# A change to a kernel

A Trainium2 kernel in raw Bass. Each change is traced through the code before it is run; then its result is given, and at the end why.

## The inputs

From the reference program:

~~~python
D_MODEL = 1024
BATCH = 1
SEQ = 1024
DEPTH = 1
PLE_DIM = 256
MIX_WIDTH = D_MODEL
POOL_WIDTH = MIX_WIDTH // 2
POOL_WINDOWS = (2, 4, 8, 16)
N_POOL_GROUPS = len(POOL_WINDOWS)
POOL_GROUP = POOL_WIDTH // N_POOL_GROUPS
HEAD_DIM = 64
ATTN_WIDTH = MIX_WIDTH - POOL_WIDTH
N_Q_HEADS = ATTN_WIDTH // HEAD_DIM
N_KV_HEADS = 2
GQA_GROUP = N_Q_HEADS // N_KV_HEADS
KV_WIDTH = N_KV_HEADS * HEAD_DIM
IN_WIDTH = POOL_WIDTH + ATTN_WIDTH + 2 * KV_WIDTH
WINDOW = 128
BLOCK = 128
D_FF = 4 * D_MODEL
LN_EPS = 1e-5
DEEPNORM_ALPHA = (2 * DEPTH) ** 0.25
DEEPNORM_BETA = (8 * DEPTH) ** -0.25
NEG_INF = -1e30
CHUNK = 64
N_PREV_CHUNKS = 8
BAND = (N_PREV_CHUNKS + 1) * CHUNK
H_A = 8
H_B = 8
W_A = H_A * HEAD_DIM
W_B = H_B * HEAD_DIM
W_MIX = W_A + W_B
W_IN = 3 * W_MIX
REL_CLIP = 128
SB_BLOCK = 128
D_FF_2 = 2816
CONV_WIDTH = 3
N_MOD = 6
EPS = 1e-6
_drawn_inputs = setup_inputs
def setup_inputs(seed=0):
    out = dict(first_inputs(seed))
    for name, value in second_inputs(seed + 1).items():
        if name != "x":
            out[name + "_2"] = value
    return out
def setup_inputs(seed=0):
    import zlib
    import numpy as np
    out = dict(_drawn_inputs(seed))
    spreads = {}
    factors = {'attn_sinks': 8.0, 'ln1_b': 2.676, 'b_ple_gate': 8.0, 'conv_b_2': 5.569}
    for name, (base, spread) in spreads.items():
        noise = np.random.default_rng([zlib.crc32(name.encode()), seed]).standard_normal(out[name].shape)
        drawn = base * np.exp(spread * noise) if base else spread * noise
        out[name] = __import__('jax').numpy.asarray(drawn.astype(out[name].dtype))
    for name, factor in factors.items():
        out[name] = (out[name] * factor).astype(out[name].dtype)
    return out
~~~

## The kernel

This version passes the check below. Parts that the changes do not touch are left out, as marked.

~~~python
import concourse.bass as bass
from concourse import mybir
from contextlib import ExitStack
F32 = mybir.dt.float32
F32R = mybir.dt.float32r
I32 = mybir.dt.int32
ALU = mybir.AluOpType
ACT = mybir.ActivationFunctionType
ds = bass.ds
P = 128
D = 1024
S = 1024
KT = D // P
RT = S // P
HB = 512
# ... lines 16 to 22 left out
WA = 5
BIG = 1e30
# ... lines 25 to 50 left out
        per = [at[0] - loads[0], at[1] - loads[1]]
# ... lines 52 to 58 left out
SEG = stream_table()
class Chain:
    def __init__(self, eng, sem):
        self.eng, self.sem, self.base, self.n, self.at = eng, sem, 0, 0, None
    def enter(self, i, per, first=0):
        self.base += self.n - first * per
        self.at, self.per, self.n = i, per, 0
    def leave(self, times):
        assert self.n == self.per, (self.n, self.per)
        self.base, self.at, self.n = self.base + times * self.per, None, 0
    def link(self, ins):
        ins.then_inc(self.sem, 1)
        self.n += 1
        if self.at is None:
            self.eng.wait_ge(self.sem, self.base + self.n)
        else:
            self.eng.wait_ge(self.sem, self.at * self.per + (self.base + self.n))
def build(nc, x, p, w_in, w_pool, pool_scale, attn_sinks, w_out, ln1_g, ln1_b, w_ff1, w_ff2,
# ... lines 77 to 83 left out
    with ctx:
        ctx.enter_context(nc.allow_non_contiguous_dma("per-feature vectors go to partitions"))
        def sem(name):
            return ctx.enter_context(nc.semaphore(name))
        top = [(nc.sbuf_base + 63) // 64 * 64]
# ... lines 89 to 92 left out
        def place(name, shape, dt, at):
            return nc.alloc_sbuf_tensor_at(name, shape, dt, offset=at)
        KB = 1024
        R_T = region(64 * KB)
        R_A = region(32 * KB)
        R_H = region(32 * KB)
        R_M = region(32 * KB)
        R_S = region(20 * KB)
        R_W = region(10 * KB)
        R_B = region(26 * KB + 64)
        def small(name, shape, dt=F32):
            n = 4
            for s_ in shape[1:]:
                n *= s_
            return place(name, shape, dt, region((n + 31) // 32 * 32))
# ... lines 108 to 114 left out
        rows2 = place("rows2", [P, RT, D], F32, R_H)
# ... lines 116 to 127 left out
        att2 = [qkv_set("2a", R_M, R_M + 8 * KB), qkv_set("2b", R_A, R_A + 8 * KB)]
# ... lines 129 to 161 left out
        d_hi = place("d_hi", [P, S], F32R, R_B + 16 * KB)
        d_lo = place("d_lo", [P, S], F32R, R_B + 20 * KB)
        pT1_hi = place("pT1_hi", [P, RT * 2 * P], F32R, R_B + 8 * KB)
        pT1_lo = place("pT1_lo", [P, RT * 2 * P], F32R, R_B + 16 * KB)
        logit1 = place("logit1", [P, 3, 2 * P + 4], F32, R_H)
        prob1 = place("prob1", [P, RING, 2 * P + 4], F32, R_H + 3200)
        NA = WA * P
# ... lines 169 to 176 stand in the diff
        wt_lo = place("wt_lo", [P, 2, HB], F32R, R_B + 18464)
        mix_gate = place("mix_gate", [P, D], F32, R_B + 22560)
        oa_junk = place("oa_junk", [P, HB], F32, R_B + 22560)
# ... lines 180 to 184 left out
        diag = place("diag", [P, 16, P], F32, R_S + 4 * KB)
        wt_hi = place("wt_hi", [P, 2, HB], F32R, R_A + 28 * KB)
        pw = place("pw", [P, 4, P], F32, R_H)
# ... lines 188 to 194 stand in the diff
        ones = small("ones", [P, P])
        modT = small("modT", [P, 48])
        b_ada = small("b_ada", [P, 48])
        c_col = small("c_col", [P, 8])
        c_act = small("c_act", [P, 8])
        pscale = small("pscale", [P, 4])
# ... lines 201 to 209 left out
        sink = small("sink", [P, 8])
# ... lines 211 to 218 left out
        rinv = small("rinv", [P, 16])
        mx = small("mx", [P, 16])
        nmx = small("nmx", [P, 16])
        den = small("den", [P, 16])
        sden = small("sden", [P, 16])
        eps = small("eps", [P, 2])
        ln_cols = small("ln_cols", [P, 32])
        wcnt_i = small("wcnt_i", [P, 16], I32)
        assert top[0] <= nc.sbuf_usable_end, top[0]
        pd = ctx.enter_context(nc.psum_tensor("pd", [P, 2, 2 * HB], F32))
        pt = ctx.enter_context(nc.psum_tensor("pt", [P, 4, HB], F32))
# ... lines 230 to 235 stand in the diff
        tile_done = sem("tile_done")
        m_rows = sem("m_rows")
        t_free = sem("t_free")
# ... lines 239 to 243 left out
        o_head = sem("o_head")
# ... lines 245 to 247 left out
        jb_lo = sem("jb_lo")
# ... lines 249 to 264 left out
        s_done = sem("s_done")
        nm_ready = sem("nm_ready")
        p_ready = sem("p_ready")
        pt_done = sem("pt_done")
        pt_hi_s = sem("pt_hi_s")
        pt_lo_s = sem("pt_lo_s")
        pv_done = sem("pv_done")
# ... lines 272 to 274 left out
        oc_hi = sem("oc_hi")
        oc_lo = sem("oc_lo")
        sink_e = sem("sink_e")
# ... lines 278 to 284 stand in the diff
        g_in = sem("g_in")
        o_done = sem("o_done")
        row_done = sem("row_done")
# ... lines 288 to 316 left out
        ss_done = sem("ss_done")
        sq_done = sem("sq_done")
        diag_rdy = sem("diag_rdy")
# ... lines 320 to 327 stand in the diff
        b_w = sem("b_w")
        b_t = sem("b_t")
# ... lines 330 to 348 left out
        CH = {n: SEG[n]["chunk"] for n in SEG}
# ... lines 350 to 357 left out
        BSTEPS = [(hh, qt, c) for qt in range(8) for c in range(1 + (qt > 3)) for hh in range(2)]
        NB = len(BSTEPS)
        NS = 4 * NB
        def stick_step(z):
            hh, qt, c = BSTEPS[z % NB]
            nt = qt - 3 if c else min(qt + 1, 4)
            return z // NB, hh, qt, c, nt, 0 if c else qt + 1 - nt
        def half_of(z):
            pair, hh, qt = stick_step(z)[:3]
# ... lines 367 to 370 left out
        JOBS2 = [("V", 0), ("V", 1), ("Q", 0), ("Q", 1), ("K", 0), ("K", 1), ("T", 0), ("T", 1)]
        NJ1, NJ2, NL2 = len(JOBS1), len(JOBS2), 6
        def job_plan(jobs, before, steps, total):
            work = [(e, kind, half, k) for e, (kind, half) in enumerate(jobs) if kind != "T" for k in range(KT)]
            parts = [[] for _ in range(total)]
            rest = work[before:]
            for g, w in enumerate(rest):
                parts[g * steps // len(rest)].append(w)
            for e, (kind, half) in enumerate(jobs):
# ... lines 380 to 397 stand in the diff
            seg = SEG[name]
            u, slot, load, t = seg["rows"][c]
            def val(per, base):
                return base if i is None else i * per + base
# ... lines 402 to 408 left out
            else:
                T = TILE[name] + t
# ... lines 411 to 431 left out
        def _(sp):
# ... lines 433 to 482 left out
            for r in range(RT):
# ... lines 484 to 487 left out
                sp.dma_start(acc[:, r, :], x[r * P:(r + 1) * P, :]).then_inc(x_back[r], 16)
            for c in range(6, 8):
                out_unit(c)
            def ff_units(name, i, i0):
                m, t = 0, 0 if name == "ffa" else 3
                for c, (u, slot, _, _) in enumerate(SEG[name]["rows"]):
                    room(name, None if isinstance(i, int) else i, c)
                    sp.sem_inc(loads, 1)
                    if u == "S":
                        sp.dma_start(raw_k(slot, 0, 8), ff1_t[:, :, ds((i * 4 + (4 * i0 + t)) * P, P)])\
                            .then_inc(raw_in[slot], 16)
                        t += 1
                    else:
# ... lines 501 to 510 stand in the diff
                    sp.dma_start(raw_k(slot, 0, 8), gate_t[:, :, ds((i * 2 + c) * P, P)]).then_inc(raw_in[slot], 16)
                    sp.dma_start(raw_k(slot, 8, 10), ple_t[:, :, ds((i * 2 + c) * P, P)]).then_inc(raw_in[slot], 16)
            def in2_load(name, base, i, c):
                _, slot, _, _ = SEG[name]["rows"][c]
                room(name, i, c)
                at = (base + (c + 2) % 3 * 512) // P + c // 3
                sp.dma_start(raw_k(slot, 0, 8), in2_t[:, :, ds((i * 2 + at) * P, P)]).then_inc(raw_in[slot], 16)
            for i in range(SEG["in2a"]["n"]):
                for c in range(SEG["in2a"]["units"]):
                    if (i, c) == (0, 3):
                        sp.wait_ge(back_cp, KT)
                        for r in range(RT):
                            sp.dma_start(x_mid[r * P:(r + 1) * P, :], acc[:, r, :]).then_inc(mid_out, 16)
# ... lines 524 to 563 left out
        def _(pool):
            def split(name, i, c):
# ... lines 566 to 585 left out
                else:
                    T = TILE[name] + t
# ... lines 588 to 602 left out
                pool.tensor_tensor(hi.rearrange("p (k n) -> p k n", n=P), src.rearrange("p (k n) -> p k n", n=P),
                                   ones[:, :].unsqueeze(1).to_broadcast([P, nk, P]), ALU.mult).then_inc(split_hi, 1)
                pool.wait_ge(split_hi, val(seg["units"], g + 1))
                pool.tensor_tensor(lo, src, hi.bitcast(F32), ALU.subtract).then_inc(w_ready, 1)
            g_n = [0]
            def then(ins):
# ... lines 609 to 615 stand in the diff
            then(pool.memset(eps[:, 1:2], RMS_EPS))
            then(pool.iota(wcnt_i[:, :], pattern=[[1, 16]], base=1, channel_multiplier=0))
            then(pool.iota(bias1[:, 0, :].bitcast(I32), pattern=[[1, 2 * P]], base=-P, channel_multiplier=-1))
            pool.wait_ge(gsetup, g_n[0])
# ... lines 620 to 627 stand in the diff
            pool.sem_inc(base_consts, 1)
            split("in", None, 0)
# ... lines 630 to 635 left out
            then(pool.affine_select(out=bias1[:, :, :], in_=bias1[:, :, :], compare_op=ALU.is_ge, fill=-BIG,
                                    base=P, pattern=[[0, 8], [-1, 2 * P]], channel_multiplier=1))
            pool.wait_ge(gsetup, g_n[0])
            pool.affine_select(out=bias1[:, :, :], in_=bias1[:, :, :], compare_op=ALU.is_gt, fill=-BIG,
                               base=0, pattern=[[0, 8], [1, 2 * P]], channel_multiplier=-1).then_inc(consts, 1)
# ... lines 641 to 652 left out
        def _(pe):
            pe.wait_ge(base_consts, 1)
            def passes(out_ap, a_hi, a_lo, b_hi, b_lo, start, stop, check=False):
                pe.matmul(out_ap, a_hi, b_hi, start=start, stop=False, skip_group_check=check)
                pe.matmul(out_ap, a_hi, b_lo, start=False, stop=False, skip_group_check=check)
                return pe.matmul(out_ap, a_lo, b_hi, start=False, stop=stop, skip_group_check=check)
# ... lines 659 to 790 left out
            def jobs2(i, q, part):
                for e, kind, half, k in part:
                    if k == 0 or kind == "T":
                        if kind != "T" and half == 0:
                            pe.wait_ge(w_ready, i * 6 + (UN["in2a"] + 3 * q + e // 2 + 1))
                        if e in (2, 3):
                            pe.wait_ge(jb_hi, i * (2 * NJ2) + (4 * NJ1 + NJ2 * q + e - 1))
                        elif e < 2:
                            pe.wait_ge(jb_lo, i * (2 * NL2) + (4 * NJ1 + NL2 * q + e - 1))
                        else:
                            pe.wait_ge(jb_lo, i * (2 * NL2) + (4 * NJ1 + NL2 * q + e - 3))
                    if kind == "T":
                        for r in range(4):
                            last = pe.transpose(pd[:, 0, half * HB + r * P:half * HB + (r + 1) * P],
                                                v_cols[:, (4 * half + r) * P:(4 * half + r + 1) * P], ident[:, :])
                    else:
# ... lines 807 to 866 stand in the diff
                if t == 5:
                    pool_mix(3)
                elif 1 <= t <= 3:
# ... lines 870 to 876 left out
            def scores1(g):
                j, hh, qt, n = step1(g)
# ... lines 879 to 883 left out
                b, k0 = slice(64 * hh, 64 * hh + 64), (qt + 1 - n) * P
# ... lines 885 to 1090 left out
            for half in range(2):
                pe.wait_ge(jb_hi, 4 * NJ1 + (3 if half else 1))
                for k in range(KT):
                    alone("K", half, k)
            for half in range(2):
                pe.wait_ge(jb_lo, 4 * NJ1 + 3 + half)
                for r in range(4):
# ... lines 1098 to 1123 stand in the diff
                if z0:
                    pe.wait_ge(b_stick, z0)
                if z0 % NB == 0:
                    pe.wait_ge(jb_lo, 4 * NJ1 + NL2 * (4 + pair) + 4)
                k0 = kt0 * P
                o = [pd[:, 1, hh * HB:hh * HB + nt * P] for hh in range(2)]
# ... lines 1130 to 1136 left out
                if c == 0:
                    for hh in range(2):
                        pe.matmul(o[hh][:, (nt - 1) * P:nt * P], ident_r[:, :], drop_r[:, :], start=False, stop=True,
                                  skip_group_check=True).then_inc(b_s, 1)
# ... lines 1141 to 1275 left out
        def _(act):
# ... lines 1277 to 1312 left out
            for t in range(5):
                tile_out(0, 0, t, evac_att)
                if t:
                    act.wait_ge(pool_mm, t)
                    act.activation(ypool[:, t - 1, :], pt[:, 0:2, :].rearrange("p a b -> p (a b)"), ACT.Copy,
                                   scale=pscale[:, t - 1:t]).then_inc(pool_out, 1)
            tile_out(0, 0, 5, evac_att)
            def stick_weight_hi(ends, q):
                for e, kind, half in ends:
                    u = next_unit(q, e) if kind != "T" and half else None
                    if u is not None:
                        hi, _, src, landed, _ = stick_unit(u)
                        act.wait_ge(*landed)
                        if u == 17:
                            act.wait_ge(w_ready, UN["in2a"] + 17)
                        act.activation(hi, src, ACT.Copy).then_inc(split_hi, 1)
            def job_hi(i, n, kv, ends, q, q_slot=0):
                for e, kind, half in ends:
                    act.wait_ge(jb_done, i * (2 * NJ2) + (n + e + 1))
                    src = pd[:, q_slot if kind == "Q" else 0, half * HB:(half + 1) * HB]
                    cols = slice(half * HB, (half + 1) * HB)
                    if kind == "V":
                        act.activation(v_cols[:, cols], src, ACT.Copy).then_inc(jb_hi, 1)
                    elif kind == "T":
                        act.activation(kv["v"][:, 4 * half:4 * half + 4, 0, :, :],
                                       src.rearrange("p (r h c) -> p r h c", h=2, c=64), ACT.Copy).then_inc(jb_hi, 1)
                    elif kind == "Q":
# ... lines 1340 to 1372 stand in the diff
            def beside1(j, s):
                if j < 3:
                    job_hi(0, NJ1 * (j + 1), att1[(j + 1) % 2], ended(PLAN1[1][s]), None)
                elif s < 8 and s % 2 == 0:
                    if s == 0:
                        act.wait_ge(jb_done, 4 * NJ1)
                    act.activation(actT_hi[:, s // 2, :], ypool[:, s // 2, :], ACT.Copy).then_inc(yp_hi, 1)
                elif s in (8, 10, 12):
                    value_hi((s - 8) // 2)
            def exps1(g):
                n, s = step1(g)[3] * P, g % 16
                act.wait_ge(nm_ready, g + 1)
                if g >= RING:
                    act.wait_ge(pt_done, g + 1 - RING)
                act.activation(prob1[:, g % RING, 0:n + 1], logit1[:, g % 3, 0:n + 1], ACT.Exp,
                               bias=nmx[:, s:s + 1], accum_out=den[:, s:s + 1]).then_inc(p_ready, 1)
            def parts1(g):
                qt, n = step1(g)[2:]
# ... lines 1391 to 1394 left out
                c0 = (2 * qt + 1 - n) * P
# ... lines 1396 to 1412 left out
                if g >= 10 and g % 8 == 6:
                    evac1((g - 14) // 8, 1)
            value_hi(3)
# ... lines 1416 to 1421 stand in the diff
            def turned_rows(name, bs, cols):
                for b in bs:
                    job, kt = TPJ[name] + b, b % 8
# ... lines 1425 to 1430 left out
                    if b % 2:
                        act.activation(actT_hi[:, kt, b // 8 * HB:(b // 8 + 1) * HB], pt[:, job % 4, :], ACT.Identity,
                                       bias=bk, scale=gk).then_inc(tp_odd, 1)
            def norm_rows(name, base, cols):
                for r in range(RT):
                    std_of(base + r)
                    act.wait_ge(shift_rdy, base + r + 1)
                    act.activation(acc[:, r, :], acc[:, r, :], ACT.Identity, bias=nmx[:, r:r + 1],
                                   scale=rinv[:, r:r + 1]).then_inc(row_done, 1)
# ... lines 1440 to 1470 left out
            with act.Fori(0, 7) as i:
                ff_tiles(i)
            ff_tiles(7, True)
            weight_hi("gate", 0, 0)
            weight_hi("gate", 0, 1)
# ... lines 1476 to 1483 stand in the diff
                if c >= 2:
                    act.wait_ge(xt_ready, c - 1)
                act.activation(gate_s[:, c % 2, :], pd[:, c % 2, :], ACT.Sigmoid, bias=b_gate[:, c:c + 1])\
# ... lines 1487 to 1539 left out
            def last_root(half):
                act.wait_ge(sq_rows, half + 1)
                act.activation(rms[:, 4 * half:4 * half + 4], pd[:, 0, half * HB:half * HB + 4], ACT.Sqrt,
                               bias=eps[:, 1:2], scale=1.0 / D).then_inc(rms_rows, 1)
# ... lines 1544 to 1553 left out
            last_square(0)
            last_sig(1)
            act.sem_inc(t_free, 1)
# ... lines 1557 to 1583 stand in the diff
                act.wait_ge(b_s, z + 1)
                if z >= 2:
                    act.wait_ge(b_w, z - 1)
                act.activation(keep[:, z % 2, 0:n], x, ACT.Sigmoid, scale=-1.0).then_inc(b_keep, 1)
# ... lines 1588 to 1590 left out
            def turned_hi(z):
# ... lines 1592 to 1595 left out
                act.activation(wt_hi[:, z % 2, 0:n], pt[:, 2 + z % 2, 0:n], ACT.Copy).then_inc(b_wh, 1)
# ... lines 1597 to 1600 left out
            def mixed_hi(b, bank):
                job, half, kt = TPJ["o2"] + b, b // 4 % 2, b // 8 * 4 + b % 4
# ... lines 1603 to 1725 left out
        def _(dve):
# ... lines 1727 to 1773 left out
            def stick_weight_lo(ends, q):
                for e, kind, half in ends:
                    u = next_unit(q, e) if kind != "T" and half else None
                    if u is not None:
                        hi, lo, src, _, n = stick_unit(u)
                        dve.wait_ge(split_hi, n)
                        dve.tensor_tensor(lo, src, hi.bitcast(F32), ALU.subtract).then_inc(w_ready, 1)
            def job_lo(i, n, kv, ends, q, q_slot=0):
                for e, kind, half in ends:
                    if kind == "V":
                        continue
                    dve.wait_ge(jb_hi, i * (2 * NJ2) + (n + e + 1))
                    src = pd[:, q_slot if kind == "Q" else 0, half * HB:(half + 1) * HB]
                    cols = slice(half * HB, (half + 1) * HB)
                    if kind == "Q":
                        hi, lo = kv["q"]
                        dve.scalar_tensor_tensor(out=lo[:, cols], in0=src, scalar=QSCALE, in1=hi[:, cols].bitcast(F32),
                                                 op0=ALU.mult, op1=ALU.subtract).then_inc(jb_lo, 1)
                    elif kind == "K":
                        hi, lo = kv["k"]
                        dve.tensor_tensor(lo[:, cols], src, hi[:, cols].bitcast(F32), ALU.subtract).then_inc(jb_lo, 1)
                    else:
# ... lines 1796 to 1850 stand in the diff
                                  ALU.subtract).then_inc(oc_lo, 1)
            def beside1(j, s):
                if j < 3:
                    job_lo(0, NJ1 * (j + 1), att1[(j + 1) % 2], ended(PLAN1[1][s]), None)
                elif s < 8 and s % 2 == 0:
                    g = s // 2
                    dve.wait_ge(yp_hi, g + 1)
                    dve.tensor_tensor(actT_lo[:, g, :], ypool[:, g, :], actT_hi[:, g, :].bitcast(F32),
                                      ALU.subtract).then_inc(yp_lo, 1)
                elif s in (8, 10, 12):
                    value_lo((s - 8) // 2)
            def top1(g):
                j, hh, qt, n = step1(g)
# ... lines 1864 to 1960 left out
            def ada_step(i, k):
# ... lines 1962 to 1964 left out
                else:
                    dve.wait_ge(ada_used, i * 8 + (k + 2))
                    ins = dve.scalar_tensor_tensor(out=ada_acc[:, :], in0=ada_raw[:, k % 2, :],
# ... lines 1968 to 2083 left out
            row_diag(1)
            for n in range(1, 2 * KT + 1):
                if n < 2 * KT:
# ... lines 2087 to 2107 stand in the diff
                        pt[:, g % 2, :].rearrange("p (r c) -> p r c", c=P))
            def tails(z):
                pair, hh, qt, c, nt, kt0 = stick_step(z)
                f, n, c1 = hh, nt * P, S - (qt + 1 - kt0 - nt) * P
# ... lines 2112 to 2117 left out
                dve.tensor_tensor(w, w, tail[:, f % 2, c1 - n + 1:c1 + 1], ALU.mult).then_inc(b_w, 1)
# ... lines 2119 to 2243 left out
            def up_tiles(i, name, nh, first, f0, last=False):
                at = 0 if i is None else i
                per = 0 if i is None else 8
                for j in range(nh):
                    dve.wait_ge(x_used, at * per + (first + 2 * j))
                    for v in range(2):
# ... lines 2250 to 2257 left out
                        ins = dve.scalar_tensor_tensor(out=y[:, 2:S], in0=u[:, 0:S - 2], scalar=cw[:, 0, ds(f, 1)],
# ... lines 2259 to 2326 left out
~~~

## The check

Each version is built for the chip and then run in the instruction-level simulator with its race detector on. The run must end, and the outputs must be finite and agree with the reference within bounds. A version can fail by a data race, a semaphore race, a deadlock, NaN or inf, wrong values, a read of memory that it has not written, or a refusal by the build. The simulator fills memory that was never written with NaN and refuses most reads of bytes that still belong to an earlier tile.

## Change 1, to the kernel above

~~~diff
--- before.py
+++ after.py
@@ -169,8 +169,7 @@
         prob2 = place("prob2", [P, 2, NA], F32, R_B)
         pT2_hi = place("pT2_hi", [P, 2, NA], F32R, R_B + 5 * KB)
         pT2_lo = place("pT2_lo", [P, 2, NA], F32R, R_B + 10 * KB)
-        bias2 = place("bias2", [P, 2, NA], F32, R_B + 15 * KB)
-        bias_up = place("bias_up", [P, 2, NA], F32, R_B + 20 * KB)
+        bias2 = [place(f"bias2{b}", [P, 2, NA], F32, R_B + (15 + 5 * b) * KB) for b in range(2)]
         stick = place("stick", [P, 3, HB], F32, R_B)
         tail = place("tail", [P, 2, S + 4], F32, R_B + 6 * KB)
         keep = place("keep", [P, 2, HB], F32, R_B + 14368)
@@ -188,7 +187,6 @@
         pwr_hi = place("pwr_hi", [P, 4, P], F32R, R_H + 2 * KB)
         pwr_lo = place("pwr_lo", [P, 4, P], F32R, R_H + 4 * KB)
         ident = small("ident", [P, P])
-        flip = small("flip", [P, P])
         drop = small("drop", [P, P])
         ident_r = small("ident_r", [P, P], F32R)
         drop_r = small("drop_r", [P, P], F32R)
@@ -230,6 +228,7 @@
         x_mid = nc.dram_tensor("x_mid", [S, D], F32).ap()
         ptT = pt[:, 2:4, :].rearrange("p a b -> p (a b)")
         ext = nc.dram_tensor("rel_ext", [8, 768], F32)
+        rel_rows = nc.dram_tensor("rel_rows", [8, P, 768], F32)
         raw_in = [sem("raw_in0"), sem("raw_in1")]
         split_hi = sem("split_hi")
         w_ready = sem("w_ready")
@@ -278,7 +277,6 @@
         yp_hi = sem("yp_hi")
         yp_lo = sem("yp_lo")
         row_rd = sem("row_rd")
-        bias_cp = sem("bias_cp")
         gb_rows = sem("gb_rows")
         cv_done = sem("cv_done")
         silu_done = sem("silu_done")
@@ -320,8 +318,7 @@
         bc_mm = sem("bc_mm")
         ext_in = sem("ext_in")
         bias_in = sem("bias_in")
-        bias_mm = sem("bias_mm")
-        bias_rdy = sem("bias_rdy")
+        rel_in = sem("rel_in")
         b_s = sem("b_s")
         b_keep = sem("b_keep")
         b_stick = sem("b_stick")
@@ -380,18 +377,18 @@
                 if kind == "T":
                     parts[total - 2 + half].append((e, kind, half, KT - 1))
             return work[:before], parts
-        def s_at(W, s):
-            return (s % 2) * HB if W * P <= HB else 0
-        def ahead(W):
-            return 2 if W * P <= HB else 1
         PLAN1 = job_plan(JOBS1, 0, 11, 16)
         N1 = 64
-        PLAN_A = job_plan(JOBS2, KT, 14, 16)
+        PLAN_A = job_plan(JOBS2, 0, 14, 16)
+        N2 = 64
         PLAN_B = job_plan(JOBS2, 0, 21, NB)
         ALONE = [("V", 0), ("Q", 0), ("V", 1), ("Q", 1), ("K", 0), ("K", 1), ("T", 0), ("T", 1)]
         def step1(g):
             j, s = g // 16, g % 16
             return j, s // 8, s % 8, min(s % 8, 1) + 1
+        def step2(z):
+            qt = z % 8
+            return z // 16, z // 8 % 2, qt, min(qt, WA - 1) + 1
         def ended(part):
             return [(e, kind, half) for e, kind, half, k in part if k == KT - 1]
         def unit_of(name, i, c):
@@ -501,10 +498,16 @@
                         sp.dma_start(raw[:, slot, 0:D], w_ff2[ds((i * 4 + (4 * i0 + m)) * P, P), :])\
                             .then_inc(raw_in[slot], 16)
                         m += 1
+            def rel_copies(h):
+                sp.dma_start(bass.AP(rel_rows, h * (P * 768), [[768, P], [1, 767]]),
+                             bass.AP(ext, h * 768, [[0, P], [1, 767]])).then_inc(rel_in, 16)
             ff_units("ffa", 0, 0)
+            sp.wait_ge(ext_in, 32)
             with sp.Fori(0, SEG["ff"]["n"]) as i:
                 ff_units("ff", i, 0)
+                rel_copies(i)
             ff_units("ffb", 0, SEG["ff"]["n"])
+            rel_copies(7)
             with sp.Fori(0, SEG["gate"]["n"]) as i:
                 for c, (u, slot, _, _) in enumerate(SEG["gate"]["rows"]):
                     room("gate", i, c)
@@ -609,7 +612,6 @@
                 g_n[0] += 1
                 ins.then_inc(gsetup, 1)
             then(pool.memset(ident[:, :], 0.0))
-            then(pool.memset(flip[:, :], 0.0))
             then(pool.memset(ones[:, :], 1.0))
             then(pool.memset(drop[:, :], 0.0))
             then(pool.memset(eps[:, 0:1], LN_EPS))
@@ -620,8 +622,6 @@
             then(pool.tensor_copy(bias1[:, 7, :], bias1[:, 0, :].bitcast(I32)))
             then(pool.affine_select(out=ident[:, :], in_=ident[:, :], compare_op=ALU.not_equal, fill=1.0,
                                     base=0, pattern=[[-1, P]], channel_multiplier=1))
-            then(pool.affine_select(out=flip[:, :], in_=flip[:, :], compare_op=ALU.not_equal, fill=1.0,
-                                    base=-(P - 1), pattern=[[1, P]], channel_multiplier=1))
             then(pool.affine_select(out=drop[:, :], in_=drop[:, :], compare_op=ALU.is_gt, fill=-BIG,
                                     base=0, pattern=[[-1, P]], channel_multiplier=1))
             pool.wait_ge(gsetup, g_n[0])
@@ -807,60 +807,6 @@
                         last = product(half, (3 * q + e // 2 + 1) % 2, half, k)
                     if k == KT - 1:
                         last.then_inc(jb_done, 1)
-            def soft_pair(W, prob, pT_hi, pT_lo, kv, st, i, per, pair, qk_ready, v_ready, before, beside):
-                (q_hi, q_lo), (k_hi, k_lo), v = kv["q"], kv["k"], kv["v"]
-                def scores(s):
-                    hh, qt = s // 8, s % 8
-                    n = min(qt, W - 1) + 1
-                    k0 = (qt - n + 1) * P
-                    if s >= ahead(W):
-                        pe.wait_ge(nm_ready, i * per + (st + s + 1 - ahead(W)))
-                    elif s == 0:
-                        qk_ready()
-                    b = slice(64 * hh, 64 * hh + 64)
-                    for c0 in range(0, n * P, HB):
-                        c1 = min(c0 + HB, n * P)
-                        last = passes(pd[:, 1, s_at(W, s) + c0:s_at(W, s) + c1], q_hi[b, qt * P:(qt + 1) * P],
-                                      q_lo[b, qt * P:(qt + 1) * P], k_hi[b, k0 + c0:k0 + c1],
-                                      k_lo[b, k0 + c0:k0 + c1], True, True)
-                    last.then_inc(s_done, 1)
-                def turn(s):
-                    pe.wait_ge(p_ready, i * per + (st + s + 1))
-                    if s >= ahead(W):
-                        pe.wait_ge(pt_lo_s, i * per + (st + s + 1 - ahead(W)))
-                    for j in range(min(s % 8, W - 1) + 1):
-                        last = pe.transpose(ptT[:, s_at(W, s) + j * P:s_at(W, s) + (j + 1) * P],
-                                            prob[:, s % 2, j * P:(j + 1) * P], ident[:, :])
-                    last.then_inc(pt_done, 1)
-                def outputs(s):
-                    hh, qt = s // 8, s % 8
-                    n = min(qt, W - 1) + 1
-                    if s == 0:
-                        v_ready()
-                        if st or pair:
-                            pe.wait_ge(o_done, i * 2 + pair)
-                    if s == 8:
-                        pe.wait_ge(o_head, i * 2 + (pair + 1))
-                    pe.wait_ge(pt_lo_s, i * per + (st + s + 1))
-                    o = pt[:, qt // 4, (qt % 4) * P:(qt % 4 + 1) * P]
-                    for j in range(n):
-                        kt = qt - n + 1 + j
-                        pe.matmul(o.rearrange("p (a b) -> p a b", b=64), pT_hi[:, s % 2, j * P:(j + 1) * P],
-                                  v[:, kt, :, hh, :],
-                                  start=j == 0, stop=False, skip_group_check=True)
-                        last = pe.matmul(o[:, 0:64], pT_lo[:, s % 2, j * P:(j + 1) * P], v[:, kt, 0, hh, :],
-                                         start=False, stop=j == n - 1, skip_group_check=True)
-                    last.then_inc(pv_done, 1)
-                scores(0)
-                before()
-                for s in range(16):
-                    if s + 1 < 16:
-                        scores(s + 1)
-                    beside(s)
-                    turn(s)
-                    if s:
-                        outputs(s - 1)
-                outputs(15)
             for t in range(6):
                 if t:
                     tile(0, 0, t, 0, t)
@@ -1098,26 +1044,53 @@
                     last = pe.transpose(pd[:, 0, half * HB + r * P:half * HB + (r + 1) * P],
                                         v_cols[:, (4 * half + r) * P:(4 * half + r + 1) * P], ident[:, :])
                 last.then_inc(jb_done, 1)
-            def bias_flip(i, pp):
-                pe.wait_ge(bias_in, i * 32 + (16 * pp + 16))
-                for hh in range(2):
-                    if hh:
-                        pe.wait_ge(bias_cp, i * 4 + (2 * pp + hh))
-                    for c0 in range(0, NA, HB):
-                        c1 = min(c0 + HB, NA)
-                        last = pe.matmul(pt[:, 2 + c0 // HB, 0:c1 - c0], flip[:, :], bias_up[:, hh, c0:c1],
-                                         start=True, stop=True)
-                    last.then_inc(bias_mm, 1)
-            def split_up_to(i, pp, n):
-                pe.wait_ge(jb_lo, i * (2 * NL2) + (4 * NJ1 + NL2 * pp + n))
-            with pe.Fori(0, 2) as i:
-                for pp in range(2):
-                    def before():
-                        jobs2(i, pp + 1, PLAN_A[0])
-                        bias_flip(i, pp)
-                    soft_pair(WA, prob2, pT2_hi, pT2_lo, att2[pp], 64 + 16 * pp, i, 32, 4 + pp,
-                              lambda: split_up_to(i, pp, 4), lambda: split_up_to(i, pp, 6),
-                              before, lambda s: jobs2(i, pp + 1, PLAN_A[1][s]))
+            def scores2(z):
+                pair, hh, qt, n = step2(z)
+                (q_hi, q_lo), (k_hi, k_lo) = att2[pair % 2]["q"], att2[pair % 2]["k"]
+                if z:
+                    pe.wait_ge(nm_ready, N1 + z)
+                if z % 16 == 0:
+                    pe.wait_ge(jb_lo, 4 * NJ1 + NL2 * pair + 4)
+                b, k0 = slice(64 * hh, 64 * hh + 64), (qt - n + 1) * P
+                for c0 in range(0, n * P, HB):
+                    c1 = min(c0 + HB, n * P)
+                    last = passes(pd[:, 1, c0:c1], q_hi[b, qt * P:(qt + 1) * P], q_lo[b, qt * P:(qt + 1) * P],
+                                  k_hi[b, k0 + c0:k0 + c1], k_lo[b, k0 + c0:k0 + c1], True, True)
+                last.then_inc(s_done, 1)
+            def turn2(z):
+                pe.wait_ge(p_ready, N1 + z + 1)
+                if z:
+                    pe.wait_ge(pt_lo_s, N1 + z)
+                for j in range(step2(z)[3]):
+                    last = pe.transpose(ptT[:, j * P:(j + 1) * P], prob2[:, z % 2, j * P:(j + 1) * P], ident[:, :])
+                last.then_inc(pt_done, 1)
+            def outputs2(z):
+                pair, hh, qt, n = step2(z)
+                v = att2[pair % 2]["v"]
+                if z % 16 == 0:
+                    pe.wait_ge(jb_lo, 4 * NJ1 + NL2 * pair + 6)
+                    pe.wait_ge(o_done, 4 + pair)
+                if z % 16 == 8:
+                    pe.wait_ge(o_head, 4 + pair + 1)
+                pe.wait_ge(pt_lo_s, N1 + z + 1)
+                o = pt[:, qt // 4, (qt % 4) * P:(qt % 4 + 1) * P]
+                for j in range(n):
+                    kt = qt - n + 1 + j
+                    pe.matmul(o.rearrange("p (a b) -> p a b", b=64), pT2_hi[:, z % 2, j * P:(j + 1) * P],
+                              v[:, kt, :, hh, :], start=j == 0, stop=False, skip_group_check=True)
+                    last = pe.matmul(o[:, 0:64], pT2_lo[:, z % 2, j * P:(j + 1) * P], v[:, kt, 0, hh, :],
+                                     start=False, stop=j == n - 1, skip_group_check=True)
+                last.then_inc(pv_done, 1)
+            scores2(0)
+            for z in range(N2 + 1):
+                if z < N2:
+                    jobs2(0, 1 + z // 16, PLAN_A[1][z % 16])
+                if z + 1 < N2:
+                    scores2(z + 1)
+                if z < N2:
+                    turn2(z)
+                if z:
+                    outputs2(z - 1)
             def scores3(z0):
                 pair, _, qt, c, nt, kt0 = stick_step(z0)
                 (q_hi, q_lo), (k_hi, k_lo) = att2[pair % 2]["q"], att2[pair % 2]["k"]
@@ -1340,33 +1313,6 @@
                         act.activation(kv["q"][0][:, cols], src, ACT.Copy, scale=QSCALE).then_inc(jb_hi, 1)
                     else:
                         act.activation(kv["k"][0][:, cols], src, ACT.Copy).then_inc(jb_hi, 1)
-            def soft_pair(prob, pT_hi, W, st, sinks, i, per, jobs):
-                def exps(s):
-                    n = (min(s % 8, W - 1) + 1) * P
-                    act.wait_ge(nm_ready, i * per + (st + s + 1))
-                    act.activation(prob[:, s % 2, 0:n], prob[:, s % 2, 0:n], ACT.Exp, bias=nmx[:, s:s + 1],
-                                   accum_out=den[:, s:s + 1]).then_inc(p_ready, 1)
-                def parts(s):
-                    n = (min(s % 8, W - 1) + 1) * P
-                    act.wait_ge(pt_done, i * per + (st + s + 1))
-                    if s >= 2:
-                        act.wait_ge(pv_done, i * per + (st + s - 1))
-                    act.activation(pT_hi[:, s % 2, 0:n], ptT[:, s_at(W, s):s_at(W, s) + n], ACT.Copy).then_inc(pt_hi_s, 1)
-                def sink_exps(hh):
-                    if sinks is not None:
-                        h = sinks + 4 * hh
-                        act.activation(sden[:, 8 * hh:8 * hh + 8], nmx[:, 8 * hh:8 * hh + 8], ACT.Exp,
-                                       bias=sink[:, h:h + 1]).then_inc(sink_e, 1)
-                for s in range(16):
-                    exps(s)
-                    if s:
-                        parts(s - 1)
-                        jobs(s - 1)
-                    if s == 8:
-                        sink_exps(0)
-                parts(15)
-                jobs(15)
-                sink_exps(1)
             def value_hi(j):
                 act.wait_ge(o_evac, 4 * j + 4)
                 act.activation(actT_hi[:, 4 + j, :], o1T[:, j, :], ACT.Copy).then_inc(oc_hi, 1)
@@ -1416,6 +1362,8 @@
             act.sem_inc(t_free, 4)
             act.dma_start(row_a[:, :], spread(ln1_g, 0, D)).then_inc(gb_in, 16)
             act.dma_start(row_b[:, :], spread(ln1_b, 0, D)).then_inc(gb_in, 16)
+            act.dma_start(ext.ap()[:, 511:767], rel_rev[:, 0:256]).then_inc(ext_in, 16)
+            act.dma_start(ext.ap()[:, 0:511].unsqueeze(2), bass.AP(rel_rev.tensor, 0, [[257, 8], [0, 511], [1, 1]])).then_inc(ext_in, 16)
             def std_of(n):
                 act.wait_ge(stat_in, n + 1)
                 act.activation(std[:, n % 2:n % 2 + 1], mv2[:, n % 2, 1:2], ACT.Sqrt, bias=eps[:, 0:1]).then_inc(std_done, 1)
@@ -1476,8 +1424,6 @@
             norm_rows("h2", 8, 16)
             act.wait_ge(m_rows, 80)
             act.dma_start(p_rows[:, :, :], p.rearrange("(r q) n -> q r n", q=P)).then_inc(p_in, 16)
-            act.dma_start(ext.ap()[:, 511:767], rel_rev[:, 0:256]).then_inc(ext_in, 16)
-            act.dma_start(ext.ap()[:, 0:511].unsqueeze(2), bass.AP(rel_rev.tensor, 0, [[257, 8], [0, 511], [1, 1]])).then_inc(ext_in, 16)
             tp_plain("p", range(4), lambda b: hid_hi[:, b % 2, (b // 2) * HB:(b // 2 + 1) * HB])
             def gate_sig(c):
                 act.wait_ge(tile_done, TILE["gate"] + c + 1)
@@ -1557,27 +1503,42 @@
             last_root(0)
             last_square(1)
             last_root(1)
+            act.wait_ge(rel_in, 16 * 8)
+            for pair in range(2):
+                act.dma_start(bias2[pair][:, :, :], bass.AP(rel_rows, 2 * pair * (P * 768) + P - 1,
+                                                            [[767, P], [P * 768, 2], [1, NA]])).then_inc(bias_in, 16)
             back_copy(6)
             for n in range(2 * KT):
                 mod_cols_of(n)
                 if n == 1:
                     back_copy(7)
-            act.wait_ge(ext_in, 32)
             act.wait_ge(mid_out, 16 * RT)
             job_hi(0, 4 * NJ1, att2[0], [(e, kind, half) for e, (kind, half) in enumerate(ALONE)], "alone", 1)
-            with act.Fori(0, 2) as i:
-                for pp in range(2):
-                    def jobs(part):
-                        job_hi(i, 4 * NJ1 + NJ2 * (pp + 1), att2[(pp + 1) % 2], ended(part), pp + 1)
-                    act.wait_ge(o_done, i * 2 + (4 + pp))
-                    act.dma_start(bias_up[:, :, :], bass.AP(ext, i * (4 * 768) + 2 * pp * 768,
-                                                            [[1, P], [768, 2], [1, NA]])).then_inc(bias_in, 16)
-                    jobs(PLAN_A[0])
-                    for hh in range(2):
-                        act.wait_ge(bias_mm, i * 4 + (2 * pp + hh + 1))
-                        act.activation(bias2[:, hh, :], pt[:, 2:4, :].rearrange("p a b -> p (a b)")[:, 0:NA],
-                                       ACT.Copy).then_inc(bias_cp, 1)
-                    soft_pair(prob2, pT2_hi, WA, 64 + 16 * pp, None, i, 32, lambda s: jobs(PLAN_A[1][s]))
+            def bias_load(pair):
+                act.dma_start(bias2[pair % 2][:, :, :], bass.AP(rel_rows, 2 * pair * (P * 768) + P - 1,
+                                                                [[767, P], [P * 768, 2], [1, NA]])).then_inc(bias_in, 16)
+            def exps2(z):
+                s, n = z % 16, step2(z)[3] * P
+                act.wait_ge(nm_ready, N1 + z + 1)
+                act.activation(prob2[:, z % 2, 0:n], prob2[:, z % 2, 0:n], ACT.Exp, bias=nmx[:, s:s + 1],
+                               accum_out=den[:, s:s + 1]).then_inc(p_ready, 1)
+            def parts2(z):
+                n = step2(z)[3] * P
+                act.wait_ge(pt_done, N1 + z + 1)
+                if z >= 2:
+                    act.wait_ge(pv_done, N1 + z - 1)
+                act.activation(pT2_hi[:, z % 2, 0:n], ptT[:, 0:n], ACT.Copy).then_inc(pt_hi_s, 1)
+            for z in range(N2 + 1):
+                if z:
+                    parts2(z - 1)
+                if z < N2:
+                    exps2(z)
+                    if z % 16 == 1 and 16 < z < 48:
+                        bias_load(z // 16 + 1)
+                if z:
+                    q, part = 1 + (z - 1) // 16, ended(PLAN_A[1][(z - 1) % 16])
+                    job_hi(0, 4 * NJ1 + NJ2 * q, att2[q % 2], part, q)
+                    stick_weight_hi(part, q)
             def signs(z):
                 n = stick_step(z)[4] * P
                 x = pd[:, 1, z % 2 * HB:z % 2 * HB + n]
@@ -1796,55 +1757,6 @@
                         v = kv["v"][:, 4 * half:4 * half + 4, :, :, :]
                         dve.tensor_tensor(v[:, :, 1, :, :], src.rearrange("p (r h c) -> p r h c", h=2, c=64),
                                           v[:, :, 0, :, :].bitcast(F32), ALU.subtract).then_inc(jb_lo, 1)
-            def soft_pair(prob, pT_hi, pT_lo, W, bias_ap, st, sinks, o_out, i, per, jobs):
-                def top(s):
-                    n = (min(s % 8, W - 1) + 1) * P
-                    dve.wait_ge(s_done, i * per + (st + s + 1))
-                    if s >= 2:
-                        dve.wait_ge(pt_done, i * per + (st + s - 1))
-                    dve.memset(nmx[:, s:s + 1], 0.0)
-                    link(dve.tensor_tensor_reduce(out=prob[:, s % 2, 0:n], in0=pd[:, 1, s_at(W, s):s_at(W, s) + n],
-                                                  in1=bias_ap(s // 8)[:, W * P - n:W * P], scale=1.0,
-                                                  scalar=-3e38, op0=ALU.add, op1=ALU.max,
-                                                  accum_out=mx[:, s:s + 1]))
-                    if sinks is None:
-                        dve.tensor_scalar(nmx[:, s:s + 1], mx[:, s:s + 1], -1.0, None, ALU.mult)\
-                            .then_inc(nm_ready, 1)
-                    else:
-                        h = sinks + 4 * (s // 8)
-                        dve.tensor_scalar(nmx[:, s:s + 1], mx[:, s:s + 1], sink[:, h:h + 1], -1.0,
-                                          ALU.max, ALU.mult).then_inc(nm_ready, 1)
-                def low(s):
-                    n = (min(s % 8, W - 1) + 1) * P
-                    dve.wait_ge(pt_hi_s, i * per + (st + s + 1))
-                    dve.tensor_tensor(pT_lo[:, s % 2, 0:n], ptT[:, s_at(W, s):s_at(W, s) + n], pT_hi[:, s % 2, 0:n].bitcast(F32),
-                                      ALU.subtract).then_inc(pt_lo_s, 1)
-                def head_out(hh):
-                    dve.wait_ge(pv_done, i * per + (st + 8 * hh + 8))
-                    c = slice(8 * hh, 8 * hh + 8)
-                    if sinks is not None:
-                        dve.wait_ge(sink_e, 2 * sinks + hh + 1)
-                        link(dve.tensor_tensor(den[:, c], den[:, c], sden[:, c], ALU.add))
-                    link(dve.reciprocal(rinv[:, c], den[:, c]))
-                    o = pt[:, 0:2, :].rearrange("p a (b n) -> p (a b) n", n=P)
-                    link(dve.tensor_copy(o_out(hh), o[:, :, 0:64]))
-                    link(dve.tensor_tensor(o_out(hh), o_out(hh), o[:, :, 64:P], ALU.add))
-                    if hh == 0:
-                        dve.sem_inc(o_head, 1)
-                    last = dve.tensor_tensor(o_out(hh), o_out(hh),
-                                             rinv[:, c].unsqueeze(2).to_broadcast([P, 8, 64]), ALU.mult)
-                    if hh == 1:
-                        last.then_inc(o_done, 1)
-                for s in range(16):
-                    top(s)
-                    if s == 9:
-                        head_out(0)
-                    if s:
-                        low(s - 1)
-                        jobs(s - 1)
-                low(15)
-                jobs(15)
-                head_out(1)
             def value_lo(j):
                 dve.wait_ge(oc_hi, j + 1)
                 dve.tensor_tensor(actT_lo[:, 4 + j, :], o1T[:, j, :], actT_hi[:, 4 + j, :].bitcast(F32),
@@ -2087,21 +1999,57 @@
                     scale_cols(n)
                 mod_rest(n - 1)
             dve.sem_inc(x_used, 8)
-            def rows_of(i, col):
-                return rows2[:, :, ds(i * 256 + col, 64)]
             job_lo(0, 4 * NJ1, att2[0], [(e, kind, half) for e, (kind, half) in enumerate(ALONE)], "alone", 1)
-            with dve.Fori(0, 2) as i:
-                ch.enter(i, 2 * (16 + 2 * 3))
-                for pp in range(2):
-                    dve.wait_ge(bias_cp, i * 4 + (2 * pp + 2))
-                    dve.memset(bias2[0:64, :, 576:640], -BIG).then_inc(bias_rdy, 1)
-                    dve.memset(bias2[64:128, :, 0:64], -BIG).then_inc(bias_rdy, 1)
-                    dve.wait_ge(bias_rdy, i * 4 + (2 * pp + 2))
-                    soft_pair(prob2, pT2_hi, pT2_lo, WA, lambda hh: bias2[:, hh, :], 64 + 16 * pp, None,
-                              lambda hh: rows_of(i, (2 * pp + hh) * 64), i, 32,
-                              lambda s: job_lo(i, 4 * NJ1 + NJ2 * (pp + 1), att2[(pp + 1) % 2],
-                                               ended(PLAN_A[1][s]), pp + 1))
-            ch.leave(2)
+            def mask_bias(pair):
+                dve.wait_ge(bias_in, 16 * (pair + 1))
+                dve.memset(bias2[pair % 2][0:64, :, 576:640], -BIG)
+                link(dve.memset(bias2[pair % 2][64:128, :, 0:64], -BIG))
+            def top2(z):
+                pair, hh, _, n = step2(z)
+                s, n = z % 16, n * P
+                dve.wait_ge(s_done, N1 + z + 1)
+                if z >= 2:
+                    dve.wait_ge(pt_done, N1 + z - 1)
+                dve.memset(nmx[:, s:s + 1], 0.0)
+                link(dve.tensor_tensor_reduce(out=prob2[:, z % 2, 0:n], in0=pd[:, 1, 0:n],
+                                              in1=bias2[pair % 2][:, hh, NA - n:NA], scale=1.0,
+                                              scalar=-3e38, op0=ALU.add, op1=ALU.max,
+                                              accum_out=mx[:, s:s + 1]))
+                dve.tensor_scalar(nmx[:, s:s + 1], mx[:, s:s + 1], -1.0, None, ALU.mult).then_inc(nm_ready, 1)
+            def low2(z):
+                n = step2(z)[3] * P
+                dve.wait_ge(pt_hi_s, N1 + z + 1)
+                dve.tensor_tensor(pT2_lo[:, z % 2, 0:n], ptT[:, 0:n], pT2_hi[:, z % 2, 0:n].bitcast(F32),
+                                  ALU.subtract).then_inc(pt_lo_s, 1)
+            def head_out(g):
+                dve.wait_ge(pv_done, N1 + 8 * g + 8)
+                c = slice(8 * (g % 2), 8 * (g % 2) + 8)
+                o_out = rows2[:, :, 64 * g:64 * g + 64]
+                link(dve.reciprocal(rinv[:, c], den[:, c]))
+                o = pt[:, 0:2, :].rearrange("p a (b n) -> p (a b) n", n=P)
+                link(dve.tensor_copy(o_out, o[:, :, 0:64]))
+                link(dve.tensor_tensor(o_out, o_out, o[:, :, 64:P], ALU.add))
+                if g < 7:
+                    dve.sem_inc(o_done if g % 2 else o_head, 1)
+                last = dve.tensor_tensor(o_out, o_out, rinv[:, c].unsqueeze(2).to_broadcast([P, 8, 64]), ALU.mult)
+                if g == 7:
+                    last.then_inc(o_done, 1)
+                else:
+                    link(last)
+            mask_bias(0)
+            mask_bias(1)
+            for z in range(N2 + 2):
+                if z < N2:
+                    top2(z)
+                if 1 <= z <= N2:
+                    low2(z - 1)
+                    q, part = 1 + (z - 1) // 16, ended(PLAN_A[1][(z - 1) % 16])
+                    job_lo(0, 4 * NJ1 + NJ2 * q, att2[q % 2], part, q)
+                    stick_weight_lo(part, q)
+                if z >= 9 and (z - 9) % 8 == 0:
+                    head_out((z - 9) // 8)
+                if z in (28, 44):
+                    mask_bias(z // 16 + 1)
             def rows3_of(g):
                 head, hf = g // 4 * 2 + g % 2, g // 2 % 2
                 return (rows2[:, 4 * hf:4 * hf + 4, HB + 64 * head:HB + 64 * head + 64],
~~~

### Trace

1. Hunks in diff order.
   - `bias2` becomes two buffers of [P, 2, NA] F32 at R_B + 15 KB and R_B + 20 KB; `bias_up` goes.
   - `flip` goes, with its memset and affine_select.
   - DRAM `rel_rows` [8, P, 768] is added. Semaphores `bias_cp`, `bias_mm`, `bias_rdy` go and `rel_in` comes.
   - `PLAN_A` has 0 items in front; `N2` = 64; `step2` is new.
   - SP copies `ext` into `rel_rows` during the ff stream.
   - PE: `soft_pair` and `bias_flip` become `scores2`, `turn2`, `outputs2` on `pd[:, 1]`, `ptT` and pt banks 0 and 1.
   - ACT: the `ext` DMAs move earlier, two `bias2` DMAs are issued after `last_root(1)`, and `exps2`, `parts2`, `bias_load` form one unrolled loop.
   - DVE: `mask_bias`, `top2`, `low2`, `head_out` are unrolled, with `stick_weight_lo` beside them.

2. Space. Each buffer is 2*640*4 = 5120 bytes, so they cover 15..20 KB and 20..25 KB of a region of 26 KB + 64. `pT2_lo` is 10..15 KB. No overlap among the stage's own tiles, and removing `flip` only shrinks the total.

3. Do the skewed reads give the old bias? Before, PE gave bias2[m, c] = ext[127 - m + c]. Now the flat index is P - 1 + 767p + c = 768p + (127 - p + c). The column spans 0 (p = 127, c = 0) to 766 (p = 0, c = 639). `rel_copies` writes columns 0..766 of each row, and `ext` is filled by 0..510 and 511..766. The head base 2*pair*(P*768), plus P*768 per hh, gives heads 2*pair and 2*pair + 1. The values agree.

4. Is `rel_rows` complete before it is read? `sp.wait_ge(ext_in, 32)` needs both `ext` DMAs in full. ACT runs `with act.Fori(0, 7)` and then tile 7, and the ff1 column index i*4 + 4*i0 + t must reach 31, so the loop has 7 trips. Copies 0..6 plus `rel_copies(7)` make 8, and `act.wait_ge(rel_in, 16 * 8)` wants all 128 increments. No partial total meets it. ACT issues the `ext` loads before its ff work, so SP's wait has no visible cycle.

5. PE and DVE on the score tile. `scores2(0)` waits for jb_lo 4*NJ1 + 4, which covers the lows of Q0, Q1, K0, K1 that occupied `pd[:, 1]` and `pd[:, 0]`. `scores2(1)` waits for nm_ready 65, given by `top2(0)` after its read. Middle: `scores2(33)` waits for 97, from `top2(32)`. Last: `scores2(63)` waits for 127, from `top2(62)`. `turn2(z)` waits for pt_lo_s N1 + z, so the lone `ptT` slot has been read. This closes.

6. Prob and pT slots. `top2(z)` overwrites `prob2[:, z % 2]` after pt_done N1 + z - 1, the transpose of step z - 2. `parts2(z)` waits for pv_done N1 + z - 1, the output of step z - 2. `low2` writes after pt_hi_s, so it inherits that. Closed.

7. Output banks: could PE and DVE lock? `head_out(0)` runs at DVE z = 9 and waits for pv_done N1 + 8, given by `outputs2(7)` in PE trip 8. PE trip 9 issues `scores2(10)` and `turn2(9)`, then `outputs2(8)` waits for o_head 5. DVE reaches `head_out(0)` after `top2(9)` and `low2(8)`, whose inputs come before that wait. For g = 1, DVE z = 17 gives o_done 5, which `outputs2(16)` waits for in PE trip 17. For g = 7, `head_out(7)` is at z = 65, the last trip of `range(N2 + 2)`. `den` slot 0 is rewritten by `exps2(16)`, behind nm_ready from `top2(16)`, after `head_out(0)`. No cycle.

8. Projection jobs. With 48 items over 14 steps, V0 ends in step 2 and T0, T1 sit in steps 14 and 15. q = 1 at z = 0, e = 0 waits for jb_lo 4*NJ1 + 5, so bank `pd[:, 0, 0:512]` was read by T0's low. For q = 2 the Q result overwrites att2[0] from about step 20, after `scores2(15)`, since MATMULs complete in program order. `next_unit` is left out, so what the new `stick_weight_*` calls do at q = 1..4 cannot be settled.

9. Reload of the bias buffers. ACT at z = 17 issues `bias_load(2)` into bias2[0] after nm_ready N1 + 18, from DVE after `top2(15)` finished reading. At z = 33 `bias_load(3)` goes into bias2[1], after `top2(31)`. DVE waits for 48 at z = 28 and 64 at z = 44. At z = 28 DVE has not reached `top2(33)`, so load 3 has not been issued and 48 can only mean loads 0, 1 and 2 (32 having been waited for). Both later waits are exact.

10. The first two loads. ACT issues, in `for pair in range(2)`, two `dma_start` calls back to back, both `.then_inc(bias_in, 16)`, with nothing between them. DVE then does `mask_bias(0)`: `dve.wait_ge(bias_in, 16 * (pair + 1))`, which is 16, and memsets `bias2[0]`. Is 16 reachable without load 0 landing? The Trainium skill's DMA page says each participating engine posts its own +1 and that completion is not FIFO per issuing engine. It warns that two in-flight DMAs on one semaphore can pass the wait early. Here 15 increments of load 0 and one of load 1 make 16 while one share of load 0 is outstanding. The outermost dim on both sides is 128, so k = 16 and all increments are real completions.

11. Does anything else order load 0 before that wait? ACT goes on to `back_copy`, `mod_cols_of`, the `mid_out` wait and `job_hi`; none of the printed ones waits for bias_in. DVE reaches `mask_bias(0)` through `jb_hi`, which carries ACT's issue order but not DMA completion. The time between makes landing likely, but no dependency states it. The old code had the next load issued only after `o_done`, hence after the previous bias had been consumed, so one load was in flight at a time. That property is gone. `mask_bias(1)` waits for 32, both in full; but it follows the memsets of `mask_bias(0)`, which would race with load 0's writes.

12. Earlier tenants of R_B + 15..25 KB. `d_hi`, `d_lo` and `pT1_lo` share those bytes, and the loads now start after `last_root(1)`. Uses of `d_hi` are in omitted lines, so a conflict there is not shown.

13. `mask_bias` memsets: the first carries no increment, the second is linked, and the DVE queue is strict FIFO, so the linked wait is the only completion signal needed for `top2`. Memset partitions 0:64 and 64:128 are disjoint from each other. The chain outside Fori waits at base + n, with `enter` and `leave` removed together.

14. Weighing. Addresses, slots, output handshakes and later reloads hold. The fault met first is the wait for 16 on `bias_in` with two unordered DMAs raising it: present on every schedule, since no printed line separates them. A possible data race on bias2[0] is its consequence and ranks behind. The likely result is a report of a semaphore race at `mask_bias(0)`; the remaining doubt is whether long-finished same-queue loads are treated as ordered.

Verdict before the run: it fails with a semaphore race (chance of passing: 25 in 100).

### Result

The version failed with a semaphore race.

~~~text
SemaphoreRace: DVE (I-15528) waits for semaphore $198 bias_in >= 16, which can be met by Activation (I-11895) (incremented it to 16) and also by Activation (I-11896) (incremented it to 32): on hardware the wait may pass after either.
~~~

## Trying a fix

Step 10 found it: I-11895 and I-11896 are the two bias2 loads, and mask_bias(0)'s wait for bias_in >= 16 counts either. Nothing before top2(0) needs bias2[0] alone, so both early masks can wait for 32, which counts both loads; 48 and 64 stay exact.

~~~diff
--- before.py
+++ after.py
@@ -2002,5 +2002,5 @@
             job_lo(0, 4 * NJ1, att2[0], [(e, kind, half) for e, (kind, half) in enumerate(ALONE)], "alone", 1)
             def mask_bias(pair):
-                dve.wait_ge(bias_in, 16 * (pair + 1))
+                dve.wait_ge(bias_in, 16 * max(pair + 1, 2))
                 dve.memset(bias2[pair % 2][0:64, :, 576:640], -BIG)
                 link(dve.memset(bias2[pair % 2][64:128, :, 0:64], -BIG))
~~~

Only the first two loads can be in flight at these waits, so 32 needs both in full; loads 2 and 3 are issued after nm_ready signals that follow the masks. Neither early load depends on mask_bias(0), so no cycle arises. What remains is what the first fault may have hidden: the stick_weight calls, whose next_unit is left out, and earlier tenants of R_B. Chance of passing: 76 in 100.

The patched version passed the check.

The run confirms the repair in the simulator only, since the patched version was not run on a chip. It cures the fault and keeps the whole change. It gives up one overlap: buffer 0 can no longer be masked while load 1 is still landing. `mask_bias(1)` already waited for both loads before `top2(0)`. ACT could instead have waited for the first load before issuing the second.

## Why change 1 failed

The rule comes from the Trainium skill's DMA page: each participating engine adds its own 1, and completion is not FIFO per issuing engine. Before the change `o_done` kept one bias load in flight at a time, so a partial count could only belong to that load.

A chip could be harmed (not run). A late share of load 0 could still overwrite the `-BIG` columns that `mask_bias(0)` had just written.

The trace in hindsight. The forecast was right; steps 10 and 11 decided it.

Step 8 is loose: "overwrites att2[0] from about step 20". Q0's matmuls begin there (16*14//48 = 4), but k = 7 is done at 23*14//48 = 6, so in PE's trip z = 22, and ACT's `job_hi` writes the result into att2[0] in its trip z = 23. The conclusion stands.

Step 8 left `next_unit` open and step 12 left the earlier users of R_B open. The patched version keeps both and passes, which settles them for this check. Step 12's list is not full: `pT1_hi`, at R_B + 8 to 16 KB, also shares the first KB of `bias2[0]`. Step 4's 7 trips are inferred, since the `SEG` table is left out.

The data race ranked second in step 14 stems from the same shared count, and the patched wait for both loads removes it too.

To carry over. When a change puts two or more DMAs in flight at once on one semaphore, check every wait for less than their combined total. Such a wait does not show that the first of them has landed; a wait for the total, or one semaphore per in-flight buffer, does.
